# A change to a kernel

A Trainium2 kernel in raw Bass. Each change is traced through the code before it is run; then its result is given, and at the end why.

## The inputs

From the reference program:

~~~python
D_MODEL = 1024
BATCH = 1
SEQ = 512
DEPTH = 2
CONV_DIM = 512
CONV_WIDTH = 3
RET_HEADS = 4
RET_HEAD_DIM = 128
RET_DIM = RET_HEADS * RET_HEAD_DIM
GLA_HEADS = 4
GLA_KEY_HEAD_DIM = 64
GLA_VAL_HEAD_DIM = 128
GLA_KEY_DIM = GLA_HEADS * GLA_KEY_HEAD_DIM
GLA_VAL_DIM = GLA_HEADS * GLA_VAL_HEAD_DIM
GLA_GATE_RANK = 16
GLA_GATE_TAU = 16.0
N_BRANCHES = 3
CHUNK = 64
D_FF = (((8 * D_MODEL + 2) // 3 + 255) // 256) * 256
ROPE_BASE = 10000.0
EPS = 1e-6
IN_COLS = 3 * CONV_DIM + 4 * RET_DIM + 2 * GLA_KEY_DIM + 2 * GLA_VAL_DIM + GLA_GATE_RANK + N_BRANCHES * D_MODEL
DEPTH_2 = 1
HEAD_DIM = 64
D_MIX = D_MODEL
N_HEADS_A = (D_MIX // 2) // HEAD_DIM
N_KV_A = 2
N_HEADS_B = (D_MIX // 2) // HEAD_DIM
DILATED_CONFIGS = ((128, 1), (512, 4), (2048, 16))
Q_BLOCK = 128
GRID_W = 64
ROPE_THETA = 10000.0
D_FF_2 = 2816
NEG_INF = -1e30
A_Q = N_HEADS_A * HEAD_DIM
A_KV = N_KV_A * HEAD_DIM
B_QKV = N_HEADS_B * HEAD_DIM
QKV_COLS = A_Q + 2 * A_KV + 3 * B_QKV
def setup_inputs(seed=0):
    out = dict(first_inputs(seed))
    for name, value in second_inputs(seed + 1).items():
        if name != "x":
            out[name + "_2"] = value
    return out
def setup_inputs(seed=0):
    import zlib
    import numpy as np
    out = dict(_drawn_inputs(seed))
    spreads = {}
    factors = {'ffn1_pre_g_2': 7.795,
     'ffn1_post_g_2': 8.0,
     'mix_pre_g_2': 4.294,
     'mix_post_g_2': 21.3,
     'q_norm_g_2': 8.0,
     'k_norm_g_2': 8.0,
     'ffn2_pre_g_2': 36.863,
     'ffn2_post_g_2': 51.389}
    for name, (base, spread) in spreads.items():
        noise = np.random.default_rng([zlib.crc32(name.encode()), seed]).standard_normal(out[name].shape)
        drawn = base * np.exp(spread * noise) if base else spread * noise
        out[name] = __import__('jax').numpy.asarray(drawn.astype(out[name].dtype))
    for name, factor in factors.items():
        out[name] = (out[name] * factor).astype(out[name].dtype)
    return out
~~~

## The kernel

This version passes the check below. Parts that the changes do not touch are left out, as marked.

~~~python
import math
from contextlib import ExitStack
import numpy as np
import concourse.bass as bass
from concourse import mybir
F32 = mybir.dt.float32
F32R = mybir.dt.float32r
I32 = mybir.dt.int32
U32 = mybir.dt.uint32
ACT = mybir.ActivationFunctionType
ALU = mybir.AluOpType
AX = mybir.AxisListType
CONSTS = 16 * 4
EXP_LN = "natural_log_exp_and_others"
P = 128
T = 512
TT = T // P
D = 1024
KD = D // P
LAYERS = 2
EPS = 1e-6
CONV, RET, GKEY, GVAL, RANK = 512, 512, 256, 512, 16
HEADS = 4
DFF = 2816
FT = DFF // P
HD = 64
NEG = -1e30
# ... lines 28 to 33 stand in the diff
LAG = 2
K_ORDER = (6, 7, 0, 1, 2, 3, 4, 5)
LATE_BANK = 5
FIRST_BANK = 4
FIRST_NO = {1: 0, 3: 1, 4: 2, 5: 3, 6: 4}
X_PARTS = 4
LAST = len(LEVELS) - 1
CONV_LEVELS = {0: 1, 1: 2, 2: 3, 3: 4, 5: 5, 6: 6, 8: 7, 9: 8, 10: LAST}
BLK = 1024
RING = 4
RAW = 2
AHEAD = RING - 1
N_HEAD = 40
GATE_ST = 6
GATE_BLOCKS = 9
N_GATES = GATE_ST * GATE_BLOCKS
GATE_OUTS = 4 * GATE_ST
N_UP = 4
UP_TURNS = FT // 2
N_DOWN = 12
DOWN_TURNS = 2
# ... lines 55 to 57 left out
N_LEAD = N_UP * LEAD
PRODUCTS = 7
PIECES = 4
ST = (FT - LEAD_F) // 2
N_ST = PRODUCTS * ST
ST_FED = 2 * ST
N_FFN = N_LEAD + N_ST + N_DOWN * DOWN_TURNS
FFN_UNFED = N_ST - ST_FED
GATE_UNFED = N_GATES - 2 * GATE_ST
W_HALF = BLK // 2
KH = KD // 2
CONVERT = tuple(range(4, 14)) + (2, 3, 0, 1) + tuple(range(14, FT))
# ... lines 70 to 73 left out
COLS_GATE = 6 * BLK
COLS_DOWN = 4 * FT * P
COLS_FFN = FT * 2 * BLK + DOWN_TURNS * COLS_DOWN
COLS_LAYER = N_HEAD * BLK + GATE_ST * COLS_GATE + KD * BLK + COLS_FFN
COLS = LAYERS * COLS_LAYER + 2 * COLS_FFN + (N_QKV + KD) * BLK
# ... lines 79 to 116 left out
    def __init__(self, sem, per, credit=0):
        self.sem, self.per, self.credit = sem, per, credit
# ... lines 119 to 123 left out
def side_banks():
    layer = [("pre0", 7), ("tm0", 6), ("ga", 4), ("z0", 7), ("z1", 6)]
    layer += [(key, 4 + i % 4) for i, key in enumerate(k for n in range(len(LEVELS)) for k in level_keys(n))]
# ... lines 127 to 149 left out
def build(nc, dram):
    ctx = ExitStack()
    with ctx:
        top = [(nc.sbuf_base + 127) // 128 * 128]
        def place(name, shape, dt=F32, offset=None):
            size = 4 * math.prod(shape[1:])
            if offset is None:
                offset = top[0]
                top[0] += (size + 31) // 32 * 32
                assert top[0] <= nc.sbuf_usable_end, name
            return nc.alloc_sbuf_tensor_at(name, shape, dt, offset=offset)
        x_at = top[0]
        x = place("x", [P, KD, T])
        xr = place("xr", [P, 4, BLK], F32, x_at)
        u_hi_at = top[0]
        u_hi = place("u_hi", [P, KD, T], F32R)
        u_lo = place("u_lo", [P, KD, T], F32R)
        raw = place("raw", [P, RAW, BLK])
        w_hi = place("w_hi", [P, RING, BLK], F32R)
        w_lo = place("w_lo", [P, RING, BLK], F32R)
        sq_consts = place("sq_consts", [P, N_SQ, P])
        gla_masks = place("gla_masks", [P, len(MASKED), HALF])
        ret_cos = place("ret_cos", [P, T])
        ret_sin = place("ret_sin", [P, T])
        r = place("r", [P, T])
        r_tm = place("r_tm", [P, TT])
        acc = place("acc", [P, T])
        par_all = place("par_all", [P, LAYERS, N_PAR])
        par = place("par", [P, N_PAR])
        par2 = place("par2", [P, N_PAR2])
        inv_freq = place("inv_freq", [P, 1])
        wa2_all = place("wa2_all", [6 * RANK, LAYERS, GKEY])
        wa_s = place("wa_s", [6 * RANK, GKEY], F32R)
        v_sum = place("v_sum", [P, TT, HEADS])
        row_max = place("row_max", [P, 4])
        row_sum = place("row_sum", [P, 4])
        row_inv = place("row_inv", [P, 4])
        wait_cell = place("wait_cell", [P, 40])
        ones_r = place("ones_r", [P, P], F32R)
        sq_hi_at = top[0]
        sq_hi = place("sq_hi", [P, 2, T], F32R)
# ... lines 191 to 202 stand in the diff
        ya_hi = region("ya_hi", [P, 4, T], 0, F32R)
        ya_lo = region("ya_lo", [P, 4, T], 8, F32R)
        ga_w = region("ga_w", [P, KD, P], 16, F32R)
        s_diag = region("s_diag", [P, HEADS, T], 16)
        s_off = region("s_off", [P, HEADS, 768], 24)
        g_v = region("g_v", [P, TT, GVAL], 36)
        ga_t = region("ga_t", [2 * RANK, T], 44)
        ga_s = region("ga_s", [6 * RANK, T], 46, F32R)
        hn_r = region("hn_r", [P, 2, T], 44)
        g_cum = region("g_cum", [P, 2, T], 48)
        g_q = region("g_q", [P, 2, T], 52)
        g_k = region("g_k", [P, 2, T], 56)
        lev_e = region("lev_e", [P, 2, T], 60)
        lev_q = [region("lev_q0", [P, 2, T], 64), region("lev_q1", [P, 2, T], 44)]
        lev_k = [region("lev_k0", [P, 2, T], 68), region("lev_k1", [P, 2, T], 81)]
        r_r = region("r_r", [P, T], 86)
        c_t = region("c_t", [P, T], 72)
        c_z = region("c_z", [P, T + 2], 74)
        c_a = region("c_a", [P, T], 77)
        c_b = region("c_b", [P, T], 79)
        z_b = region("z_b", [P, 2, T], 81)
        rot_in = region("rot_in", [P, 2, T], 48)
        rot_s = region("rot_s", [P, 2, T], 52)
        y_b = region("y_b", [P, HEADS, T], 48)
# ... lines 227 to 233 stand in the diff
        yc_lo = region("yc_lo", [P, 4, T], 24, F32R)
        yb_hi = region("yb_hi", [P, 4, T], 32, F32R)
        yb_lo = region("yb_lo", [P, 4, T], 40, F32R)
# ... lines 237 to 250 stand in the diff
        a_k = region("a_k", [P, 1, T], 8)
        a_v = region("a_v", [P, TT, P], 10)
        a_lo = region("a_lo", [P, 5, T], 0, F32R)
        a_hi = [region("a_q_hi", [P, 4, T], 36, F32R)[:, j, :] for j in range(4)] + [place("a_k_hi", [P, T], F32R, scratch_at)[:, :]]
        d_lo = region("d_lo", [P, 8, T], 12, F32R)
        d_hi = region("d_hi", [P, 8, T], 52, F32R)
        warm_r = region("warm_r", [P, T], 24, F32R)
        d_q = region("d_q", [P, 4, T], 12)
        d_k = region("d_k", [P, 4, T], 20)
        d_v = region("d_v", [P, TT, T], 28)
        bias = region("bias", [P, TT, T], 44)
        rope_tab = region("rope_tab", [P, 4, T], 44)
        prob = region("prob", [P, 4, T], 68)
        prob_t = region("prob_t", [P, 4, T], 76)
        q_in = region("q_in", [P, Q_IN, T], 68)
        q_s = region("q_s", [P, Q_S, T], 80)
        q_r = S[4]
        v_f = S[1]
        ang = [region(f"ang{i}", [P, T], 26 + 2 * i) for i in range(4)]
        pos_i = region("pos_i", [P, T], 34, I32)
# ... lines 271 to 274 left out
        gated_s = place("gated_s", [P, 2, 2, T], F32, scratch_at)
# ... lines 276 to 340 left out
        silu_g = ev("silu_g", 8)
        y_gated = ev("y_gated", 8)
# ... lines 343 to 345 left out
        mix_sum = ev("mix_sum", 4)
        mix_hi = ev("mix_hi", 4)
# ... lines 348 to 364 left out
        cm_hi = ev("cm_hi", 4)
# ... lines 366 to 374 left out
        hid_hi_ev = ev("hid_hi_done", FT)
        hid_lo_ev = ev("hid_lo_done", FT)
# ... lines 377 to 397 left out
        def token_half(hf):
            return slice(hf * TH, (hf + 1) * TH)
# ... lines 400 to 405 left out
        def pe_block(pe, bl, p, ou, e, in_hi, in_lo, k0=0, kn=KD, first=True, last=True, each_k=None, order=None):
# ... lines 407 to 410 left out
            order = range(kn) if order is None else order
            for k in order:
# ... lines 413 to 415 left out
                mm = three(ps[b][:, :], w_hi[:, s, w], w_lo[:, s, w], in_hi[:, k0 + k, :], in_lo[:, k0 + k, :],
                           first and k == order[0], last and k == order[-1])
# ... lines 418 to 462 left out
        def pe_sums_half(pe, key, s, hf, paired, li=None):
# ... lines 464 to 467 left out
            nc.tensor.matmul(use.mem[:, 0:TH], ones_c, acc[:, cols], start=True, stop=False)
            pe.wait_ge(out_sq.sem, out_sq.upto(s, KD + hf))
            if paired:
                nc.tensor.matmul(use.mem[:, 0:TH], ones_c, sq_m[hf][:, 0:TH], start=False, stop=False)
                mm = nc.tensor.matmul(use.mem[:, 0:TH], ones_c, sq_m[hf][:, TH:T], start=False, stop=True)
            else:
                mm = nc.tensor.matmul(use.mem[:, 0:TH], ones_c, sq_m[1][:, cols], start=False, stop=True)
# ... lines 475 to 511 left out
        def pe_down_end(pe, bl, p, ou, e, key, s, li=None):
            for hf in range(2):
# ... lines 514 to 518 left out
                for q, kn in enumerate(DOWN_K):
# ... lines 520 to 522 left out
                    for k in range(kn):
                        w = slice(k * P, (k + 1) * P)
                        mm = three(to[:, 0:TH], w_hi[:, b, w], w_lo[:, b, w], hid_hi[:, k0 + k, cols], hid_lo[:, k0 + k, cols],
                                   k0 + k == 0, k0 + k == FT - 1)
# ... lines 527 to 533 left out
        def pe_project_end(pe, bl, p, ou, e, in_hi, in_lo, key, s, li=None):
            for hf in range(2):
                to, cols = ps[ou.bank(e + hf)], token_half(hf)
                pe.wait_ge(drained[ou.bank(e + hf)], ou.uses(e + hf) + 1)
                for i in range(2):
# ... lines 539 to 541 left out
                    for k in range(KD):
                        w = slice(k * P, (k + 1) * P)
                        mm = three(to[:, i * TH:(i + 1) * TH], w_hi[:, b, w], w_lo[:, b, w], in_hi[:, k, cols], in_lo[:, k, cols],
# ... lines 545 to 558 left out
        def act_split(act, bl, p):
            act.wait_ge(raw_in[bl.raw(p)], bl.raw_uses(p) * 16 + 16)
            act.wait_ge(block_done, bl.n(p) + 1)
            nc.scalar.activation(w_hi[:, bl.slot(p), :], raw[:, bl.raw(p), :], ACT.Copy).then_inc(hi_split, 1)
# ... lines 563 to 566 left out
        def act_pre(act, s, gains, hf, a=0, b=KD):
            cols = token_half(hf)
            for i in range(a, b):
                k = K_ORDER[i]
                act.wait_ge(x_ready.sem, x_ready.upto(s, hf * KD + i + 1))
                nc.scalar.activation(u_hi[:, k, cols], x[:, k, cols], ACT.Copy, scale=gains[:, k:k + 1]).then_inc(u_hi_ev.sem, 1)
                if hf == 1:
                    nc.scalar.activation(sq_x[:, k, :], x[:, k, :], ACT.Square).then_inc(sq_done.sem, 1)
        def act_first(act, gains, tiles):
            for k in tiles:
                act.wait_ge(x_ready.sem, x_ready.upto(0, k + 1))
                nc.scalar.activation(u_hi[:, k, :], x[:, k, :], ACT.Copy, scale=gains[:, k:k + 1]).then_inc(u_hi_ev.sem, first_inc(k))
        def first_inc(k):
            return 1 if k < KD - 1 else 1 + KD
        def act_rsqrt(act, key, li=None, f=None):
            use = side(key, li)
            act.wait_ge(use.filled, use.n + 1)
            log = nc.scalar.activation(r[:, :], use.mem[:, :], ACT.Ln, scale=1.0 / D, bias=EPS)
# ... lines 585 to 590 left out
            nc.scalar.activation(r[:, :], r[:, :], ACT.Exp, scale=-0.5).then_inc(r_done.sem, 1)
        def act_rsqrt_half(act, key, hf, li=None, half=False, eps=EPS):
# ... lines 593 to 595 left out
            nc.scalar.activation(r[:, cols], use.mem[:, 0:TH], ACT.Ln, scale=four / D, bias=four * eps).then_inc(use.drained, 1)
            src = side(key + "ab"[hf], li)
            act.wait_ge(src.drained, src.n + 2)
            nc.scalar.activation(r[:, cols], r[:, cols], ACT.Exp, scale=-0.5).then_inc(r_done.sem, 1)
        def act_join_ffn(act, s, f, bl, ou, key, li, half, gains):
# ... lines 601 to 605 left out
            nc.scalar.activation(sq_m[1][:, 0:TH], ps[ou.bank(KD - 1)][:, 0:TH], ACT.Square).then_inc(out_sq.sem, 1)
# ... lines 607 to 613 left out
            nc.scalar.activation(sq_m[1][:, TH:T], ps[LATE_BANK][:, 0:TH], ACT.Square).then_inc(out_sq.sem, 1)
# ... lines 615 to 636 left out
        def act_r_tm(act, key, li=None):
            use = side(key, li)
            act.wait_ge(use.filled, use.n + 1)
            nc.scalar.activation(r_tm[:, :], use.mem[:, 0:T:P], ACT.Copy).then_inc(use.drained, 1)
# ... lines 641 to 651 left out
        def dve_squares(dve, s, order=K_ORDER):
            for k in range(1, KD):
# ... lines 654 to 656 left out
                nc.vector.tensor_tensor(acc[:, :], sq_x[:, order[0], :] if k == 1 else acc[:, :], sq_x[:, order[k], :],
# ... lines 658 to 706 left out
        def dve_join_ffn(dve, s, f, bl, ou, gains, out, next_gains):
# ... lines 708 to 715 left out
            dve_half(dve, s, 0, out, gains, next_gains, {KD - 1: (use.mem[:, 0:TH], use.drained, use.n + 2)},
                     {3: (bl, p + 1), 5: (bl, p + 2)})
            dve.wait_ge(r_done.sem, r_done.upto(s, 3))
            dve_half(dve, s, 1, out, gains, next_gains, {KD - 1: (ps[LATE_BANK][:, 0:TH], late_out.sem, late_out.upto(f, 1))}, {})
# ... lines 720 to 722 left out
        def dve_join_mix(dve, s, bl, p, ou, e, gains, out, next_gains):
# ... lines 724 to 729 left out
            for hf in range(2):
                use = result(ou, e + KD - 2 + hf)
                late = {KD - 2: (use.mem[:, 0:TH], None, 0), KD - 1: (use.mem[:, TH:T], use.drained, use.n + 2)}
# ... lines 733 to 742 left out
        LEFT, RIGHT = slice(0, TH), slice(TH, T)
        N1, MINUS_Z, T3, T4 = range(4)
        def st_piece(bl, f, j, i):
            if i == A21:
                return raw[:, bl.raw(N_LEAD + 1), :], raw_in[bl.raw(N_LEAD + 1)], 16 * (bl.raw_uses(N_LEAD + 1) + j) + 16
            b = (j + {A11: 0, A12: 1, A22: 2}[i]) % 3
            if b == 0:
                return raw[:, bl.raw(N_LEAD), :], raw_in[bl.raw(N_LEAD)], 16 * (bl.raw_uses(N_LEAD) + j) + 16
            return rx[:, 0 if b == 1 else 2, :], extra_in[b - 1], 16 * (f * ST + j) + 16
        def st_weights(bl, f, j, i):
            if i in (1, 5):
                return sum_p
            if i == 2:
                return sum_s[:, :]
            return st_piece(bl, f, j, {0: A11, 3: A12, 4: A21, 6: A22}[i])[0]
        def st_moving(i, k):
            if i == 0:
                return u_hi[:, k, LEFT], u_lo[:, k, LEFT]
            if i == 3:
                return u_hi[:, KH + k, LEFT], u_lo[:, KH + k, LEFT]
# ... lines 763 to 769 stand in the diff
            return ou.on(N_LEAD + 4 * j)
        def negated(k):
            return k >= LEAD_F and k % 2 == 1
        def pe_strassen(pe, s, f, bl, ou, pre, li):
            src = first_result(s)
            pe.wait_ge(src.drained, src.n + 2)
            for b in (OUT_B, OUT_C):
                nc.tensor.matmul(ps[FIRST_BANK + b][:, :], u_hi[:, 0, 0:P], u_hi[:, 0, :], start=True, stop=True)
            for j in range(ST):
                o = st_outs(ou, j)
                for i in range(PRODUCTS):
                    p = N_LEAD + PRODUCTS * j + i
                    slot, of = bl.slot(p), DEST[i]
                    pe.wait_ge(lo_split, bl.n(p) + (RAW + 1))
                    if j == 0 and i in (1, 2, 4, 6):
                        pe.wait_ge(cm_lo.sem, cm_lo.upto(f, (1, 2, 4, 6).index(i) + 1))
                    for which in (BY_GATE, BY_UP):
                        if i in (0, 1):
                            if which == BY_GATE:
                                pe.wait_ge(drained[o.bank(of)], o.uses(of) + 1)
                            elif j > 0:
# ... lines 791 to 797 left out
                        for k in range(KH):
                            w = slice(which * W_HALF + k * P, which * W_HALF + (k + 1) * P)
                            mv_hi, mv_lo = st_moving(i, k)
                            mm = three(to, w_hi[:, slot, w], w_lo[:, slot, w], mv_hi, mv_lo, i < 2 and k == 0, k == KH - 1, i >= 2)
                        mm.then_inc(gate_prod.sem if which == BY_GATE else block_done, 1)
        def pe_ffn(pe, s, f, bl, ou, pre, post, li=None, more=True):
# ... lines 804 to 810 left out
            b1, o1 = bl.on(N_LEAD + N_ST, FFN_UNFED), ou.on(N_UP * UP_TURNS)
            for m in range(KD - 1):
                k0 = 0
                for q, kn in enumerate(DOWN_K):
                    def hidden_k(k, k0=k0):
                        pe.wait_ge(hid_lo_ev.sem, hid_lo_ev.upto(f, CONVERT.index(k0 + k) + 1))
                    pe_block(pe, b1, 3 * m + q, o1, m, hid_hi, hid_lo, k0, kn, q == 0, q == 2, hidden_k if m == 0 else None,
                             FIRST_DOWN if m == 0 and q == 0 else None)
                    k0 += kn
            pe_down_end(pe, b1, 3 * (KD - 1), o1, KD - 1, post, s, li)
            if more:
                pe_first(pe, b1.on(3 * KD), o1.on(KD), s + 1, lambda: pe_sums_half(pe, post, s, 1, False, li))
            else:
                pe_sums_half(pe, post, s, 1, False, li)
        def act_ffn(act, s, f, bl, ou, pre, post, gains, li=None, half=False, next_gains=None):
            def lead_silu(k):
                src = first_result(s) if k == 0 else result(ou, 2 * k)
                act.wait_ge(src.drained, src.n + 2)
                nc.scalar.activation(f_s[k % 2][:, :], f_s[k % 2][:, :], ACT.Silu).then_inc(silu_f.sem, 1)
            def u_whole(a, b):
                for k in range(a, b):
# ... lines 832 to 838 stand in the diff
                    _, arrived, n = st_piece(bl, f, j, {0: A11, 3: A12, 6: A22}[i])
                    act.wait_ge(arrived, n)
                else:
                    act.wait_ge(w_sum.sem, w_sum.upto(f, 4 * j + {1: 1, 2: 2, 4: 3, 5: 4}[i]))
                act.wait_ge(block_done, bl.n(p) + 1)
                nc.scalar.activation(w_hi[:, bl.slot(p), :], st_weights(bl, f, j, i), ACT.Copy).then_inc(hi_split, 1)
            b1, o1 = bl.on(N_LEAD + N_ST, FFN_UNFED), ou.on(N_UP * UP_TURNS)
            def split_ahead(j, i):
                if i < PRODUCTS:
                    high(j, i)
                elif j + 1 < ST:
                    high(j + 1, i - PRODUCTS)
                else:
                    act_split(act, b1, i - PRODUCTS)
            def after(j, i, which):
                if which == BY_GATE:
                    act.wait_ge(gate_prod.sem, gate_prod.upto(f, PRODUCTS * j + i + 1))
                else:
                    act.wait_ge(block_done, bl.n(N_LEAD + PRODUCTS * j + i) + (RING + 1))
            def free_bank(j, which, of):
# ... lines 859 to 863 left out
            def fork_a(j, which):
# ... lines 865 to 867 left out
                nc.scalar.activation(st_bank(o, which, OUT_B)[:, LEFT], st_bank(o, which, OUT_A)[:, LEFT], ACT.Copy).then_inc(forked.sem, 1)
            def fork_p5(j, which):
                after(j, 1, which)
                nc.scalar.activation(S[0][:, token_half(which)], st_bank(st_outs(ou, j), which, OUT_D)[:, LEFT], ACT.Copy).then_inc(forked.sem, 1)
            def fork_u2(j, which):
                after(j, 2, which)
                nc.scalar.activation(S[1][:, token_half(which)], st_bank(st_outs(ou, j), which, OUT_B)[:, LEFT], ACT.Copy).then_inc(forked.sem, 1)
            def fork_u3(j, which):
# ... lines 876 to 878 left out
                nc.scalar.activation(st_bank(o, which, OUT_C)[:, LEFT], st_bank(o, which, OUT_B)[:, LEFT], ACT.Copy).then_inc(forked.sem, 1)
# ... lines 880 to 890 left out
            def hidden_high(k):
# ... lines 892 to 909 left out
                nc.scalar.activation(hid_hi[:, k, :], hid_f[:, k, :], ACT.Copy, scale=-1.0 if negated(k) else 1.0).then_inc(hid_hi_ev.sem, 1)
# ... lines 911 to 921 left out
            combined_high(MINUS_Z)
# ... lines 923 to 973 left out
            for k in range(18, FT):
# ... lines 975 to 981 left out
        def dve_ffn(dve, s, f, bl, ou, pre, li, post_gains, next_gains=None):
# ... lines 983 to 985 left out
                if k >= 2:
                    old = result(ou, 2 * k - 3)
                    dve.wait_ge(old.drained, old.n + 2)
                nc.vector.tensor_tensor(f_s[k % 2][:, :], use.mem[:, :], r[:, :], ALU.mult).then_inc(use.drained, 1)
            def lead_up(k):
                use = result(ou, 2 * k + 1)
                dve.wait_ge(block_done, bl.n(2 * k + 1) + (RING + 1))
                dve.wait_ge(silu_f.sem, silu_f.upto(f, k + 1))
                nc.vector.tensor_tensor(hid_f[:, k, :], use.mem[:, :], f_s[k % 2][:, :], ALU.mult).then_inc(use.drained, 1)
            def combine(c):
                b11, b12 = u_f[:, 0:KH, LEFT], u_f[:, 0:KH, RIGHT]
                b21, b22 = u_f[:, KH:KD, LEFT], u_f[:, KH:KD, RIGHT]
                n1, z = cm_f[:, N1, :, :], cm_f[:, MINUS_Z, :, :]
                in0, in1, op = ((b11, b12, ALU.subtract), (n1, b22, ALU.add), (b22, b12, ALU.subtract), (z, b21, ALU.subtract))[c]
                if c == MINUS_Z:
                    dve.wait_ge(cm_sum.sem, cm_sum.upto(f, N1 + 1))
                elif c == T4:
                    dve.wait_ge(cm_sum.sem, cm_sum.upto(f, MINUS_Z + 1))
                else:
                    dve.wait_ge(u_f_ev.sem, u_f_ev.upto(f, KD))
# ... lines 1006 to 1012 stand in the diff
                    ins = nc.vector.tensor_tensor(lo, cm_f[:, c, :, :], hi, ALU.subtract)
                ins.then_inc(cm_lo.sem, 1)
            b1, o1 = bl.on(N_LEAD + N_ST, FFN_UNFED), ou.on(N_UP * UP_TURNS)
            def low(j, i):
                p = N_LEAD + PRODUCTS * j + i
                dve.wait_ge(hi_split, bl.n(p) + 1)
                nc.vector.tensor_tensor(w_lo[:, bl.slot(p), :], st_weights(bl, f, j, i),
                                        w_hi[:, bl.slot(p), :].bitcast(F32), ALU.subtract).then_inc(lo_split, 1)
            def split_ahead(j, i):
                if i < PRODUCTS:
                    low(j, i)
                elif j + 1 < ST:
                    low(j + 1, i - PRODUCTS)
                else:
                    dve_split(dve, b1, i - PRODUCTS)
            def sum_weights(j):
                a11, a21, a22 = (st_piece(bl, f, j, i) for i in (A11, A21, A22))
                dve.wait_ge(lo_split, bl.n(N_LEAD + PRODUCTS * j - 1) + (RAW + 1))
                dve.wait_ge(a21[1], a21[2])
                dve.wait_ge(a22[1], a22[2])
# ... lines 1033 to 1057 left out
            def up_11(j):
                after(j, 3, BY_UP)
                dve.wait_ge(st_silu.sem, st_silu.upto(f, 3 * j + 1))
                emptied(nc.vector.tensor_tensor(hid_f[:, tiles(j), LEFT], bank(j, BY_UP, OUT_A), S[4][:, LEFT], ALU.mult), j, BY_UP, OUT_A)
# ... lines 1062 to 1066 left out
            def up_21(j):
                after(j, 6, BY_UP)
                dve.wait_ge(st_silu.sem, st_silu.upto(f, 3 * j + 3))
                emptied(nc.vector.tensor_tensor(hid_f[:, tiles(j) + 1, LEFT], bank(j, BY_UP, OUT_C), S[4][:, RIGHT], ALU.mult), j, BY_UP, OUT_C)
# ... lines 1071 to 1086 left out
            def hidden_right(j):
# ... lines 1088 to 1090 left out
                nc.vector.tensor_tensor(hid_f[:, k:k + 2, RIGHT], S[3][:, :].rearrange("p (t n) -> p t n", t=2),
                                        S[2][:, :].rearrange("p (t n) -> p t n", t=2), ALU.mult).then_inc(right_hid.sem, 1)
            def hidden_low(k):
                dve.wait_ge(hid_hi_ev.sem, hid_hi_ev.upto(f, CONVERT.index(k) + 1))
                if negated(k):
                    ins = nc.vector.scalar_tensor_tensor(hid_lo[:, k, :], hid_f[:, k, :], -1.0, hid_hi[:, k, :].bitcast(F32), ALU.mult, ALU.subtract)
                else:
                    ins = nc.vector.tensor_tensor(hid_lo[:, k, :], hid_f[:, k, :], hid_hi[:, k, :].bitcast(F32), ALU.subtract)
# ... lines 1099 to 1110 left out
            combine(MINUS_Z)
# ... lines 1112 to 1118 left out
            combined_low(MINUS_Z)
# ... lines 1120 to 1174 left out
            for k in range(18, FT):
# ... lines 1176 to 1219 left out
        MIX_PLACE = {G_Z: 0, G_T4: 1, G_T3: 2}
        O_FIRST, O_SECOND = 7, 8
        def gate_piece(bl, li, t, i):
            if i == A21:
                return raw[:, bl.raw(1), :], raw_in[bl.raw(1)], 16 * (bl.raw_uses(1) + t) + 16
            b = (t + {A11: 0, A12: 1, A22: 2}[i]) % 3
            if b == 0:
                return raw[:, bl.raw(0), :], raw_in[bl.raw(0)], 16 * (bl.raw_uses(0) + t) + 16
            return xr[:, 0 if b == 1 else 3, :], gate_extra_in[b - 1], 16 * (li * GATE_ST + t) + 16
        def branch_piece(li, t, s):
            return xr[:, 1, :], branch_in, 16 * (2 * (li * GATE_ST + t) + s) + 16
        gate_p, gate_s = xr[:, 2, :], sum_s[:, :]
        def gate_weights(bl, li, t, i):
            if i in (1, 5):
                return gate_p
            if i == 2:
                return gate_s
            if i >= O_FIRST:
                return branch_piece(li, t, i - O_FIRST)[0]
            return gate_piece(bl, li, t, {0: A11, 3: A12, 4: A21, 6: A22}[i])[0]
# ... lines 1240 to 1246 stand in the diff
                return u_hi[:, tile, cols], u_lo[:, tile, cols]
            c = {1: G_N1, 2: G_Z, 4: G_T3, 6: G_T4}[i]
            return gate_mixed(c, 0)[:, k, :], gate_mixed(c, 1)[:, k, :]
        def gate_set(t, s):
            return divmod(2 * t + s, 3)
        def by_set(ap):
            return ap.rearrange("p (s n) -> p s n", s=2)
        def root(cols):
            return r[:, cols].rearrange("p (o n) -> p o n", o=1).to_broadcast([P, 2, TH])
        def gate_outs(ou, t):
            return ou.on(N_HEAD + 4 * t)
        def merged_upto(t, s, tile):
            pair, branch = gate_set(t, s)
            return 2 * (2 * pair + branch - 1) + tile + 1
        block = ctx.enter_context(nc.Block())
        @block.sync
        def _(sp):
            sp.dma_start(par2[:, :], dram["par2"]).then_inc(gains_in, 16)
            def load(bl, p, col, size):
                if isinstance(col, int):
# ... lines 1267 to 1271 left out
            def ffn(s, f, pre, li, bl, col):
                for i in range(N_LEAD):
                    load(bl, i, col + i * BLK, BLK)
                col = col + N_LEAD * BLK
                def piece(j, i):
                    to, arrived, _ = st_piece(bl, f, j, i)
                    at = col + (j * PIECES + (A22, A11, A21, A12).index(i)) * BLK
                    sp.dma_start(to, dram["weights"][:, at:at + BLK]).then_inc(arrived, 16)
# ... lines 1280 to 1298 left out
                b, at = bl.on(N_LEAD + N_ST, FFN_UNFED), col + ST * PIECES * BLK
                for m in range(KD):
                    for q, kn in enumerate(DOWN_K):
# ... lines 1302 to 1308 left out
                        sp.dma_start(raw[:, b.raw(i), 0:kn * P], dram["weights"][:, at:at + kn * P]).then_inc(raw_in[b.raw(i)], 16)
                        at += kn * P
            def x_load(i):
                part = slice(i * KD // X_PARTS, (i + 1) * KD // X_PARTS)
                sp.dma_start(x[:, part, :], dram["x"][:, part, :]).then_inc(x_in[i], 16)
            load(Blocks(0), 0, 0, BLK)
            x_load(0)
            x_load(1)
            load(Blocks(0), 1, BLK, BLK)
            x_load(2)
            x_load(3)
            for li in range(LAYERS):
                bl, col = layer_blocks(li), li * COLS_LAYER
                for i in range(N_HEAD):
                    if li > 0 or i >= 2:
                        load(bl, i, col + i * BLK, BLK)
# ... lines 1325 to 1331 left out
                b, at = bl.on(N_HEAD), col + N_HEAD * BLK
                def piece(t, i):
                    to, arrived, _ = gate_piece(b, li, t, i)
                    c = at + t * COLS_GATE + (A22, A11, A21, A12).index(i) * BLK
                    sp.dma_start(to, dram["weights"][:, c:c + BLK]).then_inc(arrived, 16)
                def branch(t, s):
                    to, arrived, _ = branch_piece(li, t, s)
                    c = at + t * COLS_GATE + (4 + s) * BLK
                    sp.dma_start(to, dram["weights"][:, c:c + BLK]).then_inc(arrived, 16)
# ... lines 1341 to 1349 left out
                c2 = at + GATE_ST * COLS_GATE
                for t in range(GATE_ST):
# ... lines 1352 to 1364 left out
                    else:
                        sp.wait_ge(gate_sum.sem, gate_sum.upto(li, 4 * GATE_ST))
                        sp.dma_start(raw[:, b2.raw(0), :], dram["weights"][:, c2:c2 + BLK]).then_inc(raw_in[b2.raw(0)], 16)
                        sp.wait_ge(lo_split, b.n(p + 4) + (RAW + 1))
                        sp.dma_start(raw[:, b2.raw(1), :], dram["weights"][:, c2 + BLK:c2 + 2 * BLK]).then_inc(raw_in[b2.raw(1)], 16)
# ... lines 1370 to 1372 left out
                c = N_HEAD * BLK + GATE_ST * COLS_GATE
                for i in range(2, KD):
                    load(b, i, col + (c + i * BLK), BLK)
# ... lines 1376 to 1378 left out
                ffn(2 * li + 1, li, "pre1", li, b.on(KD), col + (c + KD * BLK))
# ... lines 1380 to 1382 left out
            for i in range(N_QKV + KD):
                load(bl, i, col + i * BLK, BLK)
# ... lines 1385 to 1390 left out
            ffn(6, 3, "pre4", None, bl.on(N_QKV + KD), col + (N_QKV + KD) * BLK)
# ... lines 1392 to 1397 left out
        def _(pool):
            credits = [(lo_split, RAW), (block_done, RING)] + [(d, 1) for d in drained]
            for i, (free, n) in enumerate(credits):
# ... lines 1401 to 1426 left out
        def _(pe):
            def level(n, li):
# ... lines 1429 to 1446 left out
                if n == LAST:
                    for t in range(2):
                        for h in range(2):
                            pe.wait_ge(use[2 * t + h].drained, use[2 * t + h].n + 1)
                        for kt in range(2):
                            for h in range(2):
                                mm = nc.tensor.matmul(use[2 * t + h].mem[:, kt * TH:kt * TH + TH], k[head_rows(h), t, tok(kt)],
                                                      q[head_rows(h), t, 0:TH], start=True, stop=True)
# ... lines 1455 to 1459 left out
                for i, bank in enumerate(use):
                    pe.wait_ge(bank.drained, bank.n + 1)
                    for c, kt in enumerate(tiles):
# ... lines 1463 to 1495 left out
            def ret_out(h, li):
# ... lines 1497 to 1504 left out
                for kt, a, b in ((0, 0, 512), (1, 512, 896), (2, 896, 1152), (3, 1152, 1280)):
                    mm = nc.tensor.matmul(use.mem[:, tok(kt, TT - kt)], r_v[:, kt, tok(h)], s[:, a:b], start=kt == 0, stop=kt == 3)
# ... lines 1507 to 1513 left out
            def layer(li):
# ... lines 1515 to 1565 left out
                for t in range(GATE_ST):
                    o = gate_outs(og, t)
                    for i in range(GATE_BLOCKS):
# ... lines 1569 to 1571 left out
                        if i >= O_FIRST:
# ... lines 1573 to 1576 left out
                            for tile in range(2):
# ... lines 1578 to 1583 left out
                                for k in range(KH):
                                    w = slice(tile * W_HALF + k * P, tile * W_HALF + (k + 1) * P)
                                    mm = three(ps[4 + n][:, :], w_hi[:, slot, w], w_lo[:, slot, w], y_hi_t[:, k, :], y_lo_t[:, k, :],
                                               k == 0, k == KH - 1)
# ... lines 1588 to 1596 left out
                        for st in range(2):
                            to = ps[o.bank(of)][:, token_half(st)]
                            for k in range(KH):
# ... lines 1600 to 1602 left out
                                mm = three(to, w_hi[:, slot, w], w_lo[:, slot, w], mv_hi, mv_lo, first, k == KH - 1, i >= 2 or st == 1)
# ... lines 1604 to 1660 left out
            def score(p):
# ... lines 1662 to 1671 left out
                for n, (q, k) in enumerate(((q_hi, k_hi), (q_lo, k_hi), (q_hi, k_lo))):
# ... lines 1673 to 1729 left out
        def _(act):
            def head_copy(n, li):
# ... lines 1732 to 1736 left out
                nc.scalar.activation(y, use.mem[:, :], ACT.Copy).then_inc(use.drained, 1)
# ... lines 1738 to 1741 left out
                if n == 0:
                    nc.scalar.activation(ones_r[:, :], ones_c, ACT.Copy)
                nc.scalar.activation(sq_hi[:, n % 2, :], sq_h[n % 2][:, :], ACT.Copy).then_inc(hn_hi.sem, 1)
            def head_rsqrt(n, li):
# ... lines 1746 to 1749 left out
                nc.scalar.activation(hn_r[:, n % 2, :], use.mem[:, :], ACT.Ln, scale=1.0 / P, bias=EPS).then_inc(use.drained, 1)
                src = side(f"var{n}", li)
                act.wait_ge(src.drained, src.n + 2)
                nc.scalar.activation(hn_r[:, n % 2, :], hn_r[:, n % 2, :], ACT.Exp, scale=-0.5).then_inc(hn_rr.sem, 1)
            def level_exp(n, li):
                act.wait_ge(lev_d.sem, lev_d.upto(li, n))
                nc.scalar.activation(both(lev_e), both(lev_e), ACT.Exp, scale=1.0 / 16).then_inc(lev_x.sem, 1)
            def take_off(n, li):
                for i, key in enumerate(level_keys(n)):
                    use = side(key, li)
                    act.wait_ge(use.filled, use.n + 1)
                    if n == LAST:
                        nc.scalar.activation(s_off[:, i, TH:3 * TH], use.mem[:, :], ACT.Copy).then_inc(use.drained, 1)
                    else:
                        nc.scalar.activation(s_off[:, 2 * i:2 * i + 2, 0:TH], by_head(use.mem), ACT.Copy).then_inc(use.drained, 1)
            def first_tap(i, ou, li):
# ... lines 1766 to 1769 left out
                nc.scalar.activation(c_a[:, :], c_z[:, 0:T], ACT.Copy, scale=par[:, P_CONV + c:P_CONV + c + 1]).then_inc(conv_a.sem, 1)
            def values(bl, p, ou, e, to, li, nth):
                for t in range(TT):
# ... lines 1773 to 1777 left out
                    nc.scalar.activation(to[:, t, :], use.mem[:, :], ACT.Copy, scale=r_tm[:, t:t + 1]).then_inc(use.drained, 1)
# ... lines 1779 to 1781 left out
            def y_high(n, li):
# ... lines 1783 to 1788 left out
                nc.scalar.activation(to[:, n % 4, :], of, ACT.Copy).then_inc(y_hi.sem, 1)
# ... lines 1790 to 1795 left out
            def layer(li):
# ... lines 1797 to 1802 left out
                nc.scalar.activation(ga_w[:, :, 0:RANK], par[:, P_WGA:].rearrange("p (k n) -> p k n", k=KD),
                                     ACT.Copy).then_inc(ga_split.sem, 1)
                nc.scalar.activation(flat(wa_s), wa2_all[:, one(li), :], ACT.Copy).then_inc(wa_split.sem, 1)
# ... lines 1806 to 1809 left out
                for i in range(2, 8):
                    split(i)
                    if i == 6:
                        src = side("ga", li)
                        act.wait_ge(src.drained, src.n + 2)
                        for part in (0, 2):
                            rows = slice(part * 2 * RANK, (part + 1) * 2 * RANK)
                            nc.scalar.activation(ga_s[rows, :], ga_t[:, :], ACT.Copy).then_inc(ga_hi.sem, 1)
# ... lines 1818 to 1828 left out
                nc.scalar.activation(both(lev_q[1]), both(lev_q[0]), ACT.Copy).then_inc(zeroed.sem, 1)
                for i in range(12):
                    split(CV + i)
                    if i == 0:
                        act.wait_ge(cum_done.sem, cum_done.upto(li, 2))
                        nc.scalar.activation(both(lev_k[1]), both(lev_k[0]), ACT.Copy).then_inc(zeroed.sem, 1)
# ... lines 1835 to 1843 left out
                for i in range(1, 8):
# ... lines 1845 to 1855 left out
                    for k in ((0, 1) if i == 7 else (i + 1,)):
                        nc.scalar.activation(x[:, k, :], x[:, k, :], ACT.Copy, scale=gains[:, k:k + 1]).then_inc(mix_x.sem, 1)
# ... lines 1858 to 1861 left out
                values(bl, RV, ou, RV, r_v, li, 1)
# ... lines 1863 to 1870 left out
                def mixed_high(c):
# ... lines 1872 to 1875 left out
                    of = {G_N1: x[:, 0:KH, LEFT], G_T3: x[:, 0:KH, RIGHT], G_T4: x[:, KH:KD, LEFT], G_Z: x[:, KH:KD, RIGHT]}[c]
                    nc.scalar.activation(gate_mixed(c, 0), of, ACT.Copy, scale=-1.0 if c == G_Z else 1.0).then_inc(mix_hi.sem, 1)
                bg = bl.on(N_HEAD)
                b, o = bl.on(N_HEAD + N_GATES, GATE_UNFED), ou.on(N_HEAD + GATE_OUTS)
                def gate_high(t, i):
# ... lines 1881 to 1893 left out
                    nc.scalar.activation(w_hi[:, bg.slot(p), :], gate_weights(bg, li, t, i), ACT.Copy).then_inc(hi_split, 1)
# ... lines 1895 to 1918 left out
                def merged_high(k):
# ... lines 1920 to 1923 left out
                    nc.scalar.activation(mg_hi[:, k, :], mg_f[:, k, :], ACT.Copy).then_inc(mg_hi_ev.sem, 1)
                for t in range(GATE_ST):
# ... lines 1926 to 1930 left out
                    nc.scalar.activation(gate_bank(t, OUT_B), gate_bank(t, OUT_A), ACT.Copy).then_inc(gate_fork.sem, 1)
# ... lines 1932 to 1938 left out
                    nc.scalar.activation(S[4][:, :], gate_bank(t, OUT_D), ACT.Copy).then_inc(gate_fork.sem, 1)
# ... lines 1940 to 1943 left out
                    nc.scalar.activation(acc[:, :], gate_bank(t, OUT_B), ACT.Copy).then_inc(gate_fork.sem, 1)
# ... lines 1945 to 1953 left out
                    nc.scalar.activation(gate_bank(t, OUT_C), gate_bank(t, OUT_B), ACT.Copy).then_inc(gate_fork.sem, 1)
# ... lines 1955 to 2005 left out
            def qk_high(j):
                act.wait_ge(rope_y.sem, rope_y.upto(0, j + 1))
                nc.scalar.activation(rope_parts(j)[0], rope_tile(j)[0], ACT.Copy).then_inc(qk_hi.sem, 1)
            def q_rsqrt(i):
# ... lines 2010 to 2014 left out
                nc.scalar.activation(q_r[:, :], use.mem[:, :], ACT.Ln, scale=n / HD, bias=n * EPS).then_inc(use.drained, 1)
                src = side(f"qvar{i}")
                act.wait_ge(src.drained, src.n + 2)
                nc.scalar.activation(q_r[:, :], q_r[:, :], ACT.Exp, scale=-0.5).then_inc(q_rr.sem, 1)
            for i in range(18):
# ... lines 2020 to 2030 left out
                if i == 11:
                    use = side("vt")
                    act.wait_ge(use.filled, use.n + 1)
                    nc.scalar.activation(a_v[:, :, :].rearrange("p t n -> p (t n)"), use.mem[:, :], ACT.Copy).then_inc(use.drained, 1)
# ... lines 2035 to 2048 left out
            for t in range(TT):
                use = side(f"dv{t}")
                act.wait_ge(use.filled, use.n + 1)
                nc.scalar.activation(d_v[:, t, :], use.mem[:, :], ACT.Copy, scale=r_tm[:, t:t + 1]).then_inc(use.drained, 1)
            for p in range(33):
                for h in range(2):
                    u = 2 * p + h
                    if p < 32:
# ... lines 2057 to 2063 left out
                        nc.scalar.activation(prob[:, u % 4, :], ps[b][:, :], ACT.Exp, bias=row_max[:, u % 4:u % 4 + 1],
                                             scale=1.0 if p < 16 else -1.0, accum_out=row_sum[:, u % 4:u % 4 + 1]).then_inc(drained[b], 1)
                if p >= 1:
                    for h in range(2):
                        v = 2 * (p - 1) + h
                        if turned_by_act(v):
# ... lines 2070 to 2073 left out
                            nc.scalar.activation(prob_t[:, v % 4, :], use.mem[:, :], ACT.Copy).then_inc(use.drained, 1)
                if p >= 6 and p % 4 == 2 or p == 32:
# ... lines 2076 to 2078 left out
                    nc.scalar.activation(u_hi[:, g, :], use.mem[:, :], ACT.Copy).then_inc(hd_hi.sem, 1)
# ... lines 2080 to 2085 left out
        def _(dve):
# ... lines 2087 to 2097 left out
            def decayed(n, li):
# ... lines 2099 to 2108 left out
                if n == LAST:
                    nc.vector.tensor_tensor(q[:, :, 0:TH], g_q[:, :, TH:T], lev_e[:, :, TH:T], ALU.mult)
                else:
                    for h in range(2):
                        rows = head_rows(h)
                        to = q[rows, :, h * TH:h * TH + TH].rearrange("p t (n b) -> p t n b", b=lev // 2)
# ... lines 2115 to 2117 left out
            def select(n, li):
                lev = LEVELS[n]
                for i, key in enumerate(level_keys(n)):
# ... lines 2121 to 2133 left out
            def y_low(n, li):
                dve.wait_ge(y_hi.sem, y_hi.upto(li, n + 1))
                hi, lo, of = ((ya_hi, ya_lo, c_a[:, :]), (yc_hi, yc_lo, y_c[:, n % 4, :]), (yb_hi, yb_lo, y_b[:, n % 4, :]))[n // 4]
                nc.vector.tensor_tensor(lo[:, n % 4, :], of, hi[:, n % 4, :].bitcast(F32), ALU.subtract).then_inc(y_lo.sem, 1)
            def conv(i, bl, ou, li):
                c, part = i // 3, i % 3
                use = result(ou, CV + i)
                dve.wait_ge(block_done, bl.n(CV + i) + (RING + 1))
                if part == 0:
# ... lines 2143 to 2145 left out
                elif part == 1:
# ... lines 2147 to 2201 left out
            def layer(li):
# ... lines 2203 to 2282 left out
                x11, x12, x21, x22 = x[:, 0:KH, LEFT], x[:, 0:KH, RIGHT], x[:, KH:KD, LEFT], x[:, KH:KD, RIGHT]
# ... lines 2284 to 2293 left out
                for t in range(TT):
                    dve.wait_ge(drained[ou.bank(RV + t)], ou.uses(RV + t) + 2)
                    nc.vector.tensor_reduce(v_sum[:, t, :], r_v[:, t, :].rearrange("p (h n) -> p h n", h=HEADS),
                                            AX.X, ALU.add).then_inc(rv_sum.sem, 1)
                for t in range(TT):
                    dve.wait_ge(rv_sum.sem, rv_sum.upto(li, t + 1))
                    v = r_v[:, t, :].rearrange("p (h n) -> p h n", h=HEADS)
# ... lines 2301 to 2313 left out
                def mixed_low(c):
                    n = MIX_ORDER.index(c)
                    dve.wait_ge(mix_hi.sem, mix_hi.upto(li, n + 1))
                    of = {G_N1: x[:, 0:KH, LEFT], G_T3: x[:, 0:KH, RIGHT], G_T4: x[:, KH:KD, LEFT], G_Z: x[:, KH:KD, RIGHT]}[c]
                    hi, lo = gate_mixed(c, 0).bitcast(F32), gate_mixed(c, 1)
                    if c == G_Z:
                        ins = nc.vector.scalar_tensor_tensor(lo, of, -1.0, hi, ALU.mult, ALU.subtract)
                    else:
                        ins = nc.vector.tensor_tensor(lo, of, hi, ALU.subtract)
# ... lines 2323 to 2505 left out
            two_pi.append(float(np.float32(round((2 * math.pi - two_pi[0]) * 2 ** 20) / 2 ** 20)))
            two_pi.append(2 * math.pi - two_pi[0] - two_pi[1])
# ... lines 2508 to 2510 left out
            step(nc.vector.tensor_scalar(ang[1][:, :], ang[0][:, :], 1 / (2 * math.pi), None, ALU.mult))
            step(nc.vector.tensor_scalar(ang[1][:, :], ang[1][:, :], magic, magic, ALU.add, ALU.subtract))
            for n, part in enumerate(two_pi):
                of = ang[0] if n == 0 else ang[2]
                step(nc.vector.scalar_tensor_tensor(ang[2][:, :], ang[1][:, :], -part, of[:, :], ALU.mult, ALU.add))
            step(nc.vector.tensor_scalar(ang[2][:, :], ang[2][:, :], 3.1415925, -3.1415925, ALU.min, ALU.max))
            step(nc.vector.scalar_tensor_tensor(ang[3][:, :], ang[2][:, :], -1.0, ang[2][:, :], ALU.mult, ALU.min))
            nc.vector.tensor_scalar(ang[3][:, :], ang[3][:, :], math.pi / 2, None, ALU.add).then_inc(trig_done, 2)
# ... lines 2519 to 2546 left out
            def qk_low(j):
                hi, lo = rope_parts(j)
                dve.wait_ge(qk_hi.sem, qk_hi.upto(0, j + 1))
                nc.vector.tensor_tensor(lo, rope_tile(j)[0], hi.bitcast(F32), ALU.subtract).then_inc(qk_lo.sem, 1)
# ... lines 2551 to 2626 left out
def tile_columns(w, c):
    k = w.shape[0] // P
# ... lines 2629 to 2631 left out
def ffn_blocks(gate, up, down):
# ... lines 2633 to 2635 left out
    for f in range(LEAD_F, FT, 2):
# ... lines 2637 to 2641 left out
def weight_stream(a):
    out = []
    for li in range(LAYERS):
# ... lines 2645 to 2647 left out
        for c in range(4):
            out += [tile_columns(w, at + c * P) for at in (0, 1024, 512)]
# ... lines 2650 to 2653 left out
        sets = [(m, at, name) for m in range(0, KD, 2) for at, name in ((5136, "w_branch_a"), (7184, "w_branch_c"), (6160, "w_branch_b"))]
        for t in range(GATE_ST):
            pair = sets[2 * t:2 * t + 2]
            for i, half in ((1, 1), (0, 0), (1, 0), (0, 1)):
                out += [tile_columns(w, at + (m + i) * P)[:, half * W_HALF:(half + 1) * W_HALF] for m, at, _ in pair]
# ... lines 2659 to 2719 left out
def kernel(**inputs):
# ... lines 2721 to 2734 left out
    dram = {k: nc.dram_tensor(f"in_{k}", v.shape, mybir.dt.from_np(v.dtype), kind="ExternalInput").ap() for k, v in arrays.items()}
# ... lines 2736 to 2740 left out
~~~

## The check

Each version is built for the chip and then run in the instruction-level simulator with its race detector on. The run must end, and the outputs must be finite and agree with the reference within bounds. A version can fail by a data race, a semaphore race, a deadlock, NaN or inf, wrong values, a read of memory that it has not written, or a refusal by the build. The simulator fills memory that was never written with NaN and refuses most reads of bytes that still belong to an earlier tile.

## Change 1, to the kernel above

~~~diff
--- before.py
+++ after.py
@@ -28,6 +28,9 @@
 LEVELS = (1, 128, 64, 32, 16, 8, 4, 2, 256, 512)
 MASKED = LEVELS[1:8]
 HALF = P // 2
+FAR = 192
+LEVEL = 256 - FAR
+SPARE = 128
 Q_IN = 6
 Q_S = 4
 TH = T // 2
@@ -191,12 +194,17 @@
         scratch_at = top[0]
         S = [place(f"scratch{i}", [P, T]) for i in range(5)]
         sq_lo = place("sq_lo", [P, 2, T], F32R, scratch_at + 2 * 4 * T)
-        arena = top[0]
+        arena = top[0] + FAR
         KB = 1024
-        place("arena", [P, 88 * KB // 4])
-        def region(name, shape, kb, dt=F32):
-            assert kb * KB + 4 * math.prod(shape[1:]) <= 88 * KB, name
-            return place(name, shape, dt, arena + int(kb * KB))
+        place("arena", [P, (FAR + 88 * KB + SPARE) // 4])
+        def region(name, shape, kb, dt=F32, at=LEVEL):
+            assert kb * KB + at + 4 * math.prod(shape[1:]) <= 88 * KB + SPARE, name
+            return place(name, shape, dt, arena + int(kb * KB) + at)
+        def parts(name, shape, kb, order):
+            made = {}
+            for n, (c, part, at) in enumerate(order):
+                made[c, part] = region(f"{name}{c}{part}", shape, kb + 4 * n, F32R, at)
+            return made
         sq_x = region("sq_x", [P, KD, T], 0)
         mix_out = region("mix_out", [P, KD, T], 0)
         ffn_out = place("ffn_out", [P, KD, T], F32, u_hi_at)
@@ -227,7 +235,7 @@
         y_c = region("y_c", [P, HEADS, T], 56)
         r_q = region("r_q", [P, HEADS, T], 64)
         r_k = region("r_k", [P, HEADS, T], 72)
-        r_v = region("r_v", [P, TT, RET], 80)
+        r_v = region("r_v", [P, TT, RET], 80, at=SPARE)
         ret_mask = region("ret_mask", [P, HEADS, T], 36)
         s_ret = region("s_ret", [P, 2, 1280], 16)
         yc_hi = region("yc_hi", [P, 4, T], 16, F32R)
@@ -237,14 +245,14 @@
         mg_f = region("mg_f", [P, KD, T], 48)
         mg_lo = region("mg_lo", [P, KD, T], 48, F32R)
         mg_hi = region("mg_hi", [P, KD, T], 64, F32R)
-        gm = region("gm", [P, 3, 2, KD // 2, T // 2], 64, F32R)
-        hid_hi = region("hid_hi", [P, FT, T], 0, F32R)
-        hid_lo = region("hid_lo", [P, FT, T], 44, F32R)
-        hid_f = region("hid_f", [P, FT, T], 44)
-        rx = region("rx", [P, 3, BLK], 0)
-        cm = region("cm", [P, 4, 2, KH, TH], 12, F32R)
-        u_f = region("u_f", [P, KD, T], 52)
-        cm_f = region("cm_f", [P, 4, KH, TH], 68)
+        gm = parts("gm", [P, KD // 2, T // 2], 64, ((0, 0, 0), (0, 1, SPARE), (1, 0, SPARE), (1, 1, SPARE), (2, 0, SPARE), (2, 1, SPARE)))
+        hid_hi = region("hid_hi", [P, FT, T], 0, F32R, at=0)
+        hid_lo = region("hid_lo", [P, FT, T], 44, F32R, at=SPARE)
+        hid_f = region("hid_f", [P, FT, T], 44, at=SPARE)
+        rx = region("rx", [P, 3, BLK], 0, at=0)
+        cm = parts("cm", [P, KH, TH], 12, ((0, 0, 0), (0, 1, 0), (1, 0, 0), (1, 1, SPARE), (2, 0, SPARE), (2, 1, SPARE), (3, 0, SPARE), (3, 1, SPARE)))
+        u_f = region("u_f", [P, KD, T], 52, at=SPARE)
+        cm_f = region("cm_f", [P, 4, KH, TH], 68, at=SPARE)
         sum_s = place("sum_s", [P, BLK], F32, sq_hi_at)
         sum_p = rx[:, 1, :]
         a_q = region("a_q", [P, 4, T], 0)
@@ -763,7 +771,7 @@
             if i == 5:
                 return u_hi[:, KH + k, RIGHT], u_lo[:, KH + k, RIGHT]
             c = {1: N1, 2: MINUS_Z, 4: T3, 6: T4}[i]
-            return cm[:, c, 0, k, :], cm[:, c, 1, k, :]
+            return cm[c, 0][:, k, :], cm[c, 1][:, k, :]
         def st_bank(o, which, of):
             return ps[o.bank(of)] if which == BY_GATE else ps[FIRST_BANK + of]
         def st_outs(ou, j):
@@ -832,7 +840,7 @@
                     nc.scalar.activation(u_f[:, k, :], x[:, k, :], ACT.Copy, scale=gains[:, k:k + 1]).then_inc(u_f_ev.sem, 1)
             def combined_high(c):
                 act.wait_ge(cm_sum.sem, cm_sum.upto(f, c + 1))
-                nc.scalar.activation(cm[:, c, 0, :, :], cm_f[:, c, :, :], ACT.Copy, scale=-1.0 if c == MINUS_Z else 1.0).then_inc(cm_hi.sem, 1)
+                nc.scalar.activation(cm[c, 0][:, :, :], cm_f[:, c, :, :], ACT.Copy, scale=-1.0 if c == MINUS_Z else 1.0).then_inc(cm_hi.sem, 1)
             def high(j, i):
                 p = N_LEAD + PRODUCTS * j + i
                 if i in (0, 3, 6):
@@ -1006,7 +1014,7 @@
                 nc.vector.tensor_tensor(cm_f[:, c, :, :], in0, in1, op).then_inc(cm_sum.sem, 1)
             def combined_low(c):
                 dve.wait_ge(cm_hi.sem, cm_hi.upto(f, c + 1))
-                hi, lo = cm[:, c, 0, :, :].bitcast(F32), cm[:, c, 1, :, :]
+                hi, lo = cm[c, 0][:, :, :].bitcast(F32), cm[c, 1][:, :, :]
                 if c == MINUS_Z:
                     ins = nc.vector.scalar_tensor_tensor(lo, cm_f[:, c, :, :], -1.0, hi, ALU.mult, ALU.subtract)
                 else:
@@ -1240,7 +1248,7 @@
         def gate_mixed(c, part):
             if c == G_N1:
                 return (u_hi, u_lo)[part][:, 0:KH, RIGHT]
-            return gm[:, MIX_PLACE[c], part, :, :]
+            return gm[MIX_PLACE[c], part][:, :, :]
         def gate_moving(i, k):
             if i in (0, 3, 5):
                 tile, cols = {0: (k, LEFT), 3: (KH + k, LEFT), 5: (KH + k, RIGHT)}[i]
~~~

### Trace

1. Hunks, in order.
   - Constants FAR=192, LEVEL=256-192=64, SPARE=128.
   - `arena` base moves by 192 bytes and the placeholder grows. `region` gains `at`, default 64. `parts` makes separate tensors.
   - `r_v`: `at=SPARE`.
   - `gm`: six parts at 64 KB, the first at 0, five at 128.
   - `hid_hi`, `rx`: at 0. `hid_lo`, `hid_f`, `u_f`, `cm_f`: at 128. `cm`: eight parts, three at 0 and five at 128.
   - `st_moving`, `combined_high`, `combined_low`, `gate_mixed`: re-indexed.
   - No semaphore, PSUM bank, DMA length or instruction count changes.

2. Space. The placeholder is 192+90112+128 = 90432 bytes = 22608 words, a multiple of 32. `region` starts at top+192 and its assert limits the end to 90112+128, so the furthest byte is 192+90240 = 90432. `hid_lo` ends at 44 KB+128+44 KB, exactly the limit; `r_v` ends at 80 KB+128+8 KB, also the limit. Growth is 320 bytes. All offsets stay multiples of 32, so fp32 element alignment holds. This closes.

3. Re-indexing. `cm[:, c, 0, k, :]` becomes `cm[c, 0][:, k, :]`, where each part is [P, KH, TH] = [128, 4, 256], 4096 bytes per partition. `parts` steps `kb + 4 * n`, and `order` runs (0,0),(0,1),(1,0)... as the old axes did. All eight `cm` keys and all six `gm` keys exist; `MIX_PLACE` gives 0, 1, 2. In `combined_low`, `cm[c, 0][:, :, :].bitcast(F32)` has shape [128,4,256], as `cm_f[:, c, :, :]` has. dtype F32R is passed positionally. Operands remain legal SBUF operands with one partition step.

4. FFN group, live together, in bytes past the arena base. `rx` is 0 to 12 KB. `cm` (0,0) is 12 to 16 KB, (0,1) to 20 KB, (1,0) to 24 KB, then (1,1) from 24 KB+128, and (3,1) ends at 44 KB+128. `hid_f` starts at 44 KB+128; its four-KB-aligned neighbours `u_f` (52 KB+128 to 68 KB+128) and `cm_f` (68 KB+128 to 84 KB+128) follow without overlap. `hid_lo` and `hid_f` share one `at`, so tile k covers tile k, which the conversion in `hidden_low` needs. `hid_hi` ends at 44 KB, short of `hid_lo`. No new overlap inside this group.

5. FFN against `sq_x`, which now sits at 64 to 16 KB+64. Does `cm` (0,1) at 16 KB now meet the last 64 bytes of `sq_x` tile 7? Yes in space. In time, `combined_low` waits `cm_hi.upto(f, c + 1)`, and `cm` (0,0) already covered `sq_x` tiles 6 and 7, so its low part comes after the write that had to be ordered against `sq_x`. At the other end, `act_pre` writes `sq_x` under `hf == 1` after `x_ready`, which follows the second half's down product. `sq_x` tile 7 now touches `hid_hi` tile 8, and all hidden reads are over by then. The rx DMA waits are left out; no finding there.

6. Mixer group, at 64 throughout except `r_v` and `gm`. `r_k` is 72 KB+64 to 80 KB+64, and `r_v` begins at 80 KB+128, so those stay apart. `gm` (2,0) and (2,1) are 80 KB+128 to 88 KB+128, exactly `r_v`, as before. `gm` (0,1), 68 KB+128 to 72 KB+128, newly covers 64 bytes of `r_k` head 0; it also covers `r_q` heads 2 and 3, read by later heads' scores, so the order that protects those plausibly covers head 0. That wait is left out.

7. `gm` (0,0) against its lower neighbour. `mg_f = region("mg_f", [P, KD, T], 48)` keeps the default 64, so it runs from 48 KB+64 to 64 KB+64. `gm` (0,0) is at 64 KB+0. They share bytes 65536 to 65599. Before, `mg_f` ended at 64 KB where `gm` began. The shared bytes are `mg_f` tile 7, columns 496 to 511, and `gm` (0,0), k=0, columns 0 to 15: with `G_Z: 0`, the high part of Z for its first 16 tokens.

8. Are both live at once? `c = {1: G_N1, 2: G_Z, 4: G_T3, 6: G_T4}[i]` shows that PE reads `gm` (0,0) at product i=2 of every t, so in t=0, in t=3, and last in t=5. `sets` orders columns by pairs m=0, 2, 4, 6 with three branches each, and `gate_set(t, s)` is `divmod(2 * t + s, 3)`.
   - t=0: (0,0) and (0,1).
   - t=3: 6 and 7 give (2,0) and (2,1).
   - t=4, s=1: divmod(9, 3) = (3, 0), pair 3, tiles 6 and 7.
   - t=5: (3,1) and (3,2).
   
   So pair 3's first branch result exists at the end of t=4, while one more read of Z by PE remains at t=5.

9. Where does that first result go? `merged_upto` is 2*(2*pair+branch-1)+tile+1: four merges per pair, for branches 1 and 2, with branch 0 only a starting value. `gated_s` is [P, 2, 2, T], two sets of two tiles, which t=5 reuses. So the branch-0 product has to rest in `mg_f` tiles 6 and 7. The writing lines in the vector queue are left out, so this is an inference from the counters and sizes. If it instead stayed in scratch until t=5's branch step, the first store would come after i=2 and nothing would be hit.

10. Is the t=4 store ordered before or after PE's t=5 i=2 read? The tile-7 product needs branch block i=8 of t=4, PE's last block of that turn. PE then goes to i=0, 1, 2 of t=5. The shown waits concern drained gate banks and weight splits. The block (5,2) is index 47, and its ring slot frees at block 43, which is (4,7), before the branch block; its low split can therefore precede the merge. The credits `(lo_split, RAW)` and `(block_done, RING)` know nothing of `mg_f`. No semaphore in view orders a `mg_f` store after the last Z read, because the two never shared bytes earlier. The Trainium skill states that engines run in parallel and synchronise only through semaphores, and that unsynchronised access to the same memory is a hazard.

11. Consequence. A detector sees a VectorE write and a TensorE read of 64 bytes per partition with nothing between them. Should some left-out wait order the store first, Z's first 16 tokens at k=0 become merged values, and the simulator refuses PE's read of bytes that then belong to `mg_f`.

12. Weighing. Space, shapes, FFN placement and the retention neighbours close or rest on waits unchanged by the diff. The 64-byte overlap of `mg_f` tile 7 with `gm` (0,0) is certain in space and, by the set order, very probably live at t=4 to t=5. The forecast is a data race, and a pass only if the hidden store is late.

Verdict before the run: it fails with a data race (chance of passing: 20 in 100).

### Result

The version failed with a data race.

~~~text
RaceCondition: Single-core race (core 0)
WRITE(gm00_125) without proper synchronization with prior op WRITE(y_c_112) which is DVE instruction #246, but this WRITE is only synchronized with DVE instructions through #245.
Prior Instruction I-25486 : DVE TensorTensor wait:S[silu_g]>=4 out=[dt.float32@y_c_112_set+1536:[[2048, 128], [1, 512]]] in=[dt.float32@y_c_112_set+1536:[[2048, 128], [1, 512]], dt.float32@scratch1_77_set:[[512, 128], [1, 512]]] op=AluOpType.mult  update:S[y_gated]++1
Current Instruction I-20383 : ACT Activation wait:S[mix_sum]>=4 out=[dt.float32r@gm00_125_set:[[1024, 128], [1, 1024]]] in=[dt.float32@x_49_set+2304:[[4096, 128], [512, 4], [1, 256]], 0, -1, 0] func=ActivationFunctionType.Copy  update:S[mix_hi]++1
~~~

## Trying a fix

Step 7 found the bytes, but the partner here is another tile. ACT's write of `gm00` (Z's high part, `x` from 2304) is ordered only after DVE #245; #246, the `y_gated` multiply of `y_c` head 3 (+1536), follows. `y_c` at 56 KB with the default 64 ends at 64 KB+64. `gm` (0, 0), placed at 64 KB with `at` 0, shares its last 64 bytes: columns 496 to 511. Before, the tiles only met, so `mix_sum` need not cover the multiply. The entry `(0, 0, 0)` set this off; `mg_f` tile 7 meets it the same way. A repair that moves this part must start it no lower than 64 KB+64 and end it by 68 KB+128. LEVEL does both, restoring its alignment with `r_q` and `mg_hi`; a further wait would leave the `mg_f` overlap open.

~~~diff
--- before.py
+++ after.py
@@ -246,5 +246,5 @@
         mg_lo = region("mg_lo", [P, KD, T], 48, F32R)
         mg_hi = region("mg_hi", [P, KD, T], 64, F32R)
-        gm = parts("gm", [P, KD // 2, T // 2], 64, ((0, 0, 0), (0, 1, SPARE), (1, 0, SPARE), (1, 1, SPARE), (2, 0, SPARE), (2, 1, SPARE)))
+        gm = parts("gm", [P, KD // 2, T // 2], 64, ((0, 0, LEVEL), (0, 1, SPARE), (1, 0, SPARE), (1, 1, SPARE), (2, 0, SPARE), (2, 1, SPARE)))
         hid_hi = region("hid_hi", [P, FT, T], 0, F32R, at=0)
         hid_lo = region("hid_lo", [P, FT, T], 44, F32R, at=SPARE)
~~~

`gm` (0, 0) now spans 64 KB+64 to 68 KB+64: it begins where `y_c` and `mg_f` end, and leaves 64 bytes before (0, 1). It covers `r_q` heads 0 and 1 and `mg_hi` tiles 0 and 1, as before the change. No total or count moves. The risk left is a fault in a later phase, such as `cm` over the end of `sq_x` or an early write whose left-out wait is too narrow; a pass is likely. Chance of passing: 83 in 100.

The patched version passed the check.

The run confirms that with `(0, 0, LEVEL)` the reported pair no longer meets; it was not run on a chip. The patch cures the fault by parting the bytes, adds no wait, and gives up only the zero offset of this one part. The same line parts `mg_f` tile 7 from `gm` (0, 0), but no run showed a race on that pair.

## Why change 1 failed

Two engines that touch the same bytes, at least one of them writing, need an order made by semaphores, directly or through other engines; the message and the code give this rule. Before the change, disjoint addresses alone protected these lines. A run on a chip could go wrong too: the Trainium skill calls unsynchronised access to the same memory by two engines a real hazard, and either Z's high part or the gated values could lose data.

The trace in hindsight. The verdict was right, through a partly wrong cause. Step 7 decided it: the overlap at bytes 65536 to 65599 holds. But it named `mg_f` alone, and `y_c`, which ends at the same byte, was the partner reported.

Step 11, "a VectorE write and a TensorE read", is not the reported pair: that is a DVE write and an ACT write. Step 4, "follow without overlap", is false: `hid_f` spans 44 KB+128 to 88 KB+128 and contains `u_f` and `cm_f`, as before the change. Its "No new overlap inside this group" is false at the level of tiles: `cm` (1,1) now ends at 28 KB+128 and covers the first 128 bytes of `hid_hi` tile 14, which it only met before. That overlap stays in the patched version, where the check accepts it.

Steps 9 and 10 rest on left-out lines, and no run tested the `mg_f` race; the patched version lacks that overlap. The overlaps in steps 5 and 6 (`sq_x` against `cm`, `r_k` against `gm` (0,1)) stay in the patched version, where the check accepts them.

To carry over. When a change gives overlaid regions different byte offsets, compare each region's bytes, tile by tile, with those of every region that overlaps or met it, at its start and at its end, and ask for each new shared byte which semaphore orders the two engines.
